# A change to a kernel

A Trainium2 kernel in Tile for eight cores. Each change is traced through the code before it is run; then its result is given, and at the end why.

## The inputs

From the reference program:

~~~python
D_MODEL = 1024
BATCH = 1
SEQ = 1024
DEPTH = 1
CTX_LEN = 256
GRID_W = 64
MIX_WIDTH = D_MODEL
POOL_WIDTH = MIX_WIDTH // 2
POOL_GROUPS = 4
POOL_GROUP_W = POOL_WIDTH // POOL_GROUPS
POOL_WINDOWS = (2, 4, 8, 16)
GLA_WIDTH = MIX_WIDTH - POOL_WIDTH
GLA_HEADS = 4
GLA_DV = GLA_WIDTH // GLA_HEADS
GLA_DK = GLA_DV // 2
GLA_QK = GLA_HEADS * GLA_DK
GATE_RANK = 16
GATE_NORM = 16.0
CHUNK = 32
N_EXPERTS = 16
N_GROUPS = 4
EXPERTS_PER_GROUP = N_EXPERTS // N_GROUPS
TOP_K = 2
D_EXPERT = D_MODEL // 2
MOE_BLOCK = 128
N_MOD = 6
EPS = 1e-6
IN_SPLITS = (POOL_WIDTH, POOL_WIDTH + GLA_QK, POOL_WIDTH + 2 * GLA_QK,
             POOL_WIDTH + 2 * GLA_QK + GLA_WIDTH, POOL_WIDTH + 2 * GLA_QK + 2 * GLA_WIDTH)
IN_WIDTH = IN_SPLITS[-1] + 2 * GATE_RANK
kernel_name = "hybrid_pool_gla_moe_prefix_dit"
_drawn_inputs = setup_float32
def setup_float32(seed: int = 0) -> dict:
    key = jax.random.key(0)
    ks = jax.random.split(key, 22)
    nrm = lambda kk, shape, scale: scale * jax.random.normal(kk, shape, jnp.float32)
    return {
        "x": nrm(ks[0], (BATCH, SEQ, D_MODEL), 1.0),
        "c": nrm(ks[1], (BATCH, D_MODEL), 1.0),
        "ctx": nrm(ks[2], (BATCH, CTX_LEN, D_MODEL), 1.0),
        "c_ctx": nrm(ks[3], (D_MODEL,), 1.0),
        "w_mod": nrm(ks[4], (DEPTH, D_MODEL, N_MOD * D_MODEL), 0.5 * D_MODEL ** -0.5),
        "b_mod": nrm(ks[5], (DEPTH, N_MOD * D_MODEL), 0.02),
        "norm1": 1.0 + nrm(ks[6], (DEPTH, D_MODEL), 0.05),
        "norm2": 1.0 + nrm(ks[7], (DEPTH, D_MODEL), 0.05),
        "w_in": nrm(ks[8], (DEPTH, D_MODEL, IN_WIDTH), D_MODEL ** -0.5),
        "w_gk2": nrm(ks[9], (DEPTH, 2, GATE_RANK, GLA_QK), GATE_RANK ** -0.5),
        "b_gk": nrm(ks[10], (DEPTH, 2, GLA_QK), 0.5),
        "w_pool": nrm(ks[11], (DEPTH, POOL_GROUPS, POOL_GROUP_W, POOL_GROUP_W), POOL_GROUP_W ** -0.5),
        "pool_scale": 1.0 + nrm(ks[12], (DEPTH, POOL_WIDTH), 0.1),
        "gla_gain": 1.0 + nrm(ks[13], (DEPTH, GLA_DV), 0.05),
        "w_out": nrm(ks[14], (DEPTH, MIX_WIDTH, D_MODEL), MIX_WIDTH ** -0.5),
        "w_router": nrm(ks[15], (D_MODEL, N_EXPERTS), D_MODEL ** -0.5),
        "router_bias": nrm(ks[16], (N_EXPERTS,), 0.01),
        "w1": nrm(ks[17], (DEPTH, N_EXPERTS, D_MODEL, D_EXPERT), D_MODEL ** -0.5),
        "w3": nrm(ks[18], (DEPTH, N_EXPERTS, D_MODEL, D_EXPERT), D_MODEL ** -0.5),
        "w2": nrm(ks[19], (DEPTH, N_EXPERTS, D_EXPERT, D_MODEL), D_EXPERT ** -0.5),
        "norm_f": 1.0 + nrm(ks[20], (D_MODEL,), 0.05),
    }
def setup_float32(seed=0):
    import zlib
    import numpy as np
    out = dict(_drawn_inputs(seed))
    spreads = {}
    factors = {'ctx': 4.025, 'c_ctx': 4.714, 'gla_gain': 3.256}
    for name, (base, spread) in spreads.items():
        noise = np.random.default_rng([zlib.crc32(name.encode()), seed]).standard_normal(out[name].shape)
        drawn = base * np.exp(spread * noise) if base else spread * noise
        out[name] = __import__('jax').numpy.asarray(drawn.astype(out[name].dtype))
    for name, factor in factors.items():
        out[name] = (out[name] * factor).astype(out[name].dtype)
    return out
def setup_inputs():
    return {k: jnp.asarray(v).astype(jnp.bfloat16) for k, v in setup_float32(0).items()}
~~~

## The kernel

This version passes the check below. Parts that the changes do not touch are left out, as marked.

~~~python
import numpy as np
import ml_dtypes
from concourse import mybir, bass
from concourse.libnrt import PhysicalAddress, get_dma_mask_from_physical, logical_to_physical_core_id
ALL = ("core_a", "core_b", "hbm")
GRP = [list(range(8))]
BF = mybir.dt.bfloat16
F32 = mybir.dt.float32
I32 = mybir.dt.int32
ENG = (mybir.EngineType.PE, mybir.EngineType.Activation, mybir.EngineType.DVE, mybir.EngineType.Pool, mybir.EngineType.SP)
OP = mybir.AluOpType
AF = mybir.ActivationFunctionType
AX = mybir.AxisListType
CAP = 40
GROUPS = ((0, 16), (16, 16), (32, 8))
NJ = len(GROUPS)
WINDOWS = (2, 4, 8, 16)
BIG = 1e30
def input_shard_spec():
    return {
        "x": (None, ALL, None),
        "ctx": (None, ALL, None),
        "c": (None, ALL),
        "c_ctx": (ALL,),
        "w_mod": (None, ALL, None),
    }
def _box(n, w):
    m = np.zeros((n, n))
    for i in range(n):
        lo, hi = max(i - w // 2, 0), min(i + w - w // 2, n)
        m[lo:hi, i] = 1.0 / (hi - lo)
    return m
def _tables():
    t = np.arange(128)
    s = t[:, None]
    i = t[None, :]
    ident = np.eye(128)
    kt = np.zeros((128, 2, 4, 128))
    qt = np.zeros((128, 2, 128))
# ... lines 40 to 50 left out
    iota = np.tile(1.0 + np.arange(CAP)[None, :], (128, 1)).astype(float)
    early = np.concatenate([ident, np.ones((128, 128))], 1)
    late = np.concatenate([
        kst.reshape(128, -1), kt.reshape(128, -1), qt.reshape(128, -1), mask.reshape(128, -1), iota], 1)
    rows = np.zeros((8, 128, 4, 8, 2))
    cols = np.zeros((128, 5, 128))
    p = np.arange(128)
    for g, w in enumerate(WINDOWS):
        rm, cm = _box(16, w), _box(64, w)
        for a in range(8):
# ... lines 61 to 67 left out
def kernel(tc, ins, outs):
    nc = tc.nc
    V, A, T, G, S = nc.vector, nc.scalar, nc.tensor, nc.gpsimd, nc.sync
# ... lines 71 to 76 left out
    def bc(ap, shape):
        return ap.to_broadcast(shape)
    def after(load, inst):
        tc.add_manual_dep(load.ins, inst.ins.name,
                          mybir.DependencyInfo(mybir.DependencyClass.Sync, mybir.DependencyReason.DATA),
                          reason="load issue order")
    with tc.sbuf_pool(name="rx", bufs=1) as rx, tc.sbuf_pool(name="sb", bufs=1) as sb, \
            tc.sbuf_pool(name="wk", bufs=1) as wk, tc.psum_pool(name="ps", bufs=8) as ps, tc.manual_schedule():
        def bank(shape, dt=F32, name="bank"):
            return ps.tile(shape, dt, tag="b", name=name)
        def warmup(n):
            w = bank([128, 256], name="wb")
            for _ in range(n):
                T.matmul(w[:], ident, early[:], start=True, stop=True)
        def sload(dst, src, eng=None):
            return (eng or S).dma_start(out=dst, in_=src)
        m1g = rx.tile([128, 8, 32], F32, name="m1g")
        m2g = rx.tile([128, 8, 32], F32, name="m2g")
        kvr = rx.tile([128, 8, 2, 2, 33], BF, name="kvr")
        snr = rx.tile([128, 8, 2, 32], BF, name="snr")
        ug = rx.tile([128, 8, 512], BF, name="ug")
        xrecv = [[rx.tile([128, 8, 4 * CAP], BF, name=f"xrecv{e}{i}") for i in range(2)] for e in range(2)]
        yrt = [[rx.tile([8 * n, 1024], BF, name=f"yrecv{i}{c0}") for c0, n in GROUPS] for i in range(2)]
        warm = sb.tile([1, 2], F32, name="warm")
        V.memset(warm[:], 0.0)
        def preload(func, src=None):
            A.activation(warm[:, 1:2], warm[:, 0:1] if src is None else src, func)
        preload(AF.Tanh)
        cp = sb.tile([2, 128], BF, name="cp")
        sload(cp[0:1, :], ins["c"][:, :])
        sload(cp[1:2, :], ins["c_ctx"][:].rearrange("(o p) -> o p", o=1), A)
        wm1 = sb.tile([128, 2048], BF, tag="wm1", name="wm1")
        sload(wm1[:], ins["w_mod"][0, :, 0:2048])
        early = sb.tile([128, 256], BF, name="early")
        sload(early[:], early_d[:, :], A)
        xt = sb.tile([128, 1024], BF, name="xt")
        sload(xt[:], ins["x"][0, :, :])
        ct = sb.tile([32, 1024], BF, name="ct")
        sload(ct[:], ins["ctx"][0, :, :], A)
        ident = early[:, 0:128]
        ones = early[:, 128:256]
        vp = sb.tile([69, 128], BF, name="vp")
        sload(vp[0:48, :], ins["b_mod"][0, :].rearrange("(a p) -> a p", p=128), G)
        sload(vp[48:56, :], ins["norm1"][0, :].rearrange("(a p) -> a p", p=128), G)
        winQK = sb.tile([128, 8, 512], BF, tag="W0", name="winQK")
        def load_win(lo, hi, tag, nm):
            t = winQK[:, :, lo - 512:hi - 512] if tag == "W0" else sb.tile([128, 8, hi - lo], BF, tag=tag, name="win" + nm)
            return t, sload(t[:], ins["w_in"][0, :, lo:hi].rearrange("(k p) f -> p k f", p=128))
# ... lines 125 to 128 left out
        w2g = sb.tile([33, 512], BF, name="w2g")
# ... lines 130 to 133 left out
        late = sb.tile([128, late_np.shape[1]], BF, name="late")
        KST = late[:, 0:256].rearrange("p (d f) -> p d f", d=2)
        KT = late[:, 256:1280].rearrange("p (d f) -> p d f", d=2)
        QT = late[:, 1280:1536].rearrange("p (d f) -> p d f", d=2)
        MASK = late[:, 1536:1792].rearrange("p (d f) -> p d f", d=2)
        TRI = KST[:, 1, :]
        IOTA = late[:, 1792:1792 + CAP]
        mhalf = sb.tile([128, 4], F32, name="mhalf")
        V.memset(mhalf[:], -0.5)
        onesf = sb.tile([128, 128], F32, name="onesf")
        V.memset(onesf[:], 1.0)
        ss = sb.tile([128, 1], F32, name="ss")
        ssc = sb.tile([32, 1], F32, name="ssc")
        rT = sb.tile([33, 160], BF, name="rT")
        V.memset(rT[32:33, :], 1.0)
        mone = sb.tile([128, 1], F32, name="mone")
        V.memset(mone[:], -1.0)
        rp = sb.tile([128, 8], F32, name="rp")
        V.memset(rp[:], -BIG)
        rpg = sb.tile([128, 8], F32, name="rpg")
        V.memset(rpg[:], -BIG)
        gsc = sb.tile([128, 8], F32, name="gsc")
        V.memset(gsc[:], -2.0 * BIG)
        ncap = sb.tile([1, 1], F32, name="ncap")
        V.memset(ncap[:], -float(CAP))
        gates = {}
        wm2 = sb.tile([128, 4096], BF, tag="wm2", name="wm2")
        rowt = sb.tile([128, 64], BF, name="rowt")
        colt = sb.tile([128, 5, 128], BF, name="colt")
        wpool = sb.tile([128, 4, 128], BF, name="wpool")
        wr = sb.tile([128, 8, 16], BF, name="wr")
        rbias = sb.tile([128, 16], BF, name="rbias")
        wouth = [sb.tile([128, 4, 1024], BF, tag=f"og{i}", name=f"wout{i}") for i in range(2)]
        normfb = sb.tile([128, 1024], BF, name="normfb")
# ... lines 168 to 186 left out
        with tc.collective(replica_groups=GRP, sems=9 + 2 * NJ,
# ... lines 188 to 190 left out
            def gather(dst, src_, pat, mode):
                r = free.pop(0)
                inc = cc.remote_dma_broadcast_einops(dst, src_, remote_sem=r, **{mode: pat})
                cc.wait_inc(r, inc, acquire=[dst])
            th0 = wk.tile([2, 128], F32, name="th0")
            A.activation(th0[:], cp[:], AF.Tanh, scale=0.5)
            preload(AF.Softplus, th0[0:1, 0:1])
            cs = wk.tile([2, 128], F32, name="cs")
            V.scalar_tensor_tensor(cs[:], th0[:], 1.0, cp[:], OP.add, OP.mult)
            csb = wk.tile([2, 128], BF, name="csb")
            V.tensor_scalar(csb[:], cs[:], 0.5, None, OP.mult)
            pc = bank([128, 2], F32)
            T.matmul(pc[:], csb[:], ident[0:2, 0:2], start=True, stop=True)
            cT = sb.tile([128, 2], BF, name="cT")
            cTi = V.tensor_copy(cT[:], pc[:])
            pm1 = bank([128, 16, 2])
            for c in range(16):
                T.matmul(pm1[:, c, :], wm1[:, c * 128:(c + 1) * 128], cT[:], start=True, stop=True)
            m1 = sb.tile([128, 32], F32, name="m1")
            m1i = V.tensor_copy(m1[:], pm1[:].rearrange("p a b -> p (a b)"))
            after(gates["m1"], cTi)
            gather(m1g[:], m1[:], "R p f -> S p R f", "repeat")
            def rstd_of(ss, n, width, nm):
                p = ss.shape[0]
                m = wk.tile([p, width], F32, name=nm + "_m")
                V.tensor_scalar(m[:], ss, 1.0 / n, 1e-6, OP.mult, OP.add)
                r = sb.tile([p, width], F32, name=nm)
                G.tensor_tensor(r[:], m[:], mhalf[0:p, 0:width], OP.pow)
                return r
            junk = wk.tile([128, 1024], BF, tag="junk", name="junk")
            A.activation(junk[:], xt[:], AF.Square, accum_out=ss[:, 0:1])
            rsx = rstd_of(ss[:, 0:1], 1024.0, 1, "rsx")
            junk2 = wk.tile([32, 1024], BF, tag="junk2", name="junk2")
            A.activation(junk2[:], ct[:], AF.Square, accum_out=ssc[:])
            rsc = rstd_of(ssc[:], 1024.0, 1, "rsc")
            xn = sb.tile([128, 1024], BF, tag="xn", name="xn")
            V.tensor_scalar(xn[:], xt[:], rsx[:, 0:1], None, OP.mult)
            pv = bank([128, 69], F32)
            T.matmul(pv[:], vp[:], ident[0:69, 0:69], start=True, stop=True)
            vT = sb.tile([128, 69], F32, name="vT")
            V.tensor_copy(vT[:], pv[:])
            bm, n1T, n2T, psT = vT[:, 0:48], vT[:, 48:56], vT[:, 56:64], vT[:, 64:68]
            gT5 = sb.tile([128, 1], F32, name="gT5")
            V.tensor_scalar(gT5[:], vT[:, 68:69], 0.5, None, OP.mult)
            cn = sb.tile([32, 1024], BF, tag="cn", name="cn")
            V.tensor_scalar(cn[:], ct[:], rsc[0:32, 0:1], None, OP.mult)
            warmup(10)
            px = [bank([128, 4, 128], BF, name=f"px{i}") for i in range(2)]
            pcx = bank([128, 8, 32], BF, name="pcx")
            for k in range(8):
                T.transpose(px[k % 2][:, k // 2, 0:128], xn[:, k * 128:(k + 1) * 128], ident)
            for k in range(8):
                T.transpose(pcx[:, k, :], cn[:, k * 128:(k + 1) * 128], ident[0:32, 0:32])
            pxr = bank([128, 8, 128], BF)
            for k in range(8):
                T.transpose(pxr[:, k, :], xt[:, k * 128:(k + 1) * 128], ident)
            warmup(4)
            m1r = wk.tile([128, 16, 2], F32, name="m1r")
            V.tensor_reduce(m1r[:].rearrange("p a b -> p (a b)"), m1g[:].rearrange("p r f -> p f r"), AX.X, OP.add)
            mA = sb.tile([128, 8, 2], F32, name="mA")
            mB = sb.tile([128, 8, 2], F32, name="mB")
            b1 = bc(bm[:, 0:16].rearrange("p (a o) -> p a o", o=1), [128, 16, 2])
            n1p = wk.tile([128, 8, 2], F32, name="n1p")
# ... lines 254 to 257 left out
            hcf = wk.tile([128, 8, 32], F32, tag="junk2", name="hcf")
            V.tensor_tensor(hcf[:], pcx[:], bc(mA[:, :, 1:2], [128, 8, 32]), OP.mult)
            hc_ = sb.tile([128, 8, 32], BF, name="hc_")
            G.tensor_tensor(hc_[:], hcf[:], bc(mB[:, :, 1:2], [128, 8, 32]), OP.add)
            hx = []
            for k in range(8):
                h = sb.tile([128, 128], BF, name=f"hx{k}")
# ... lines 265 to 270 left out
            xT = sb.tile([128, 8, 128], BF, name="xT")
            pr = bank([32, 160])
            for k in range(8):
                T.matmul(pr[:, 0:128], winR[:, k, :], hx[k][:], start=(k == 0), stop=(k == 7), skip_group_check=True)
            for k in range(8):
                T.matmul(pr[:, 128:160], winR[:, k, :], hc_[:, k, :], start=False, stop=(k == 7), skip_group_check=True)
            V.tensor_copy(rT[0:32, :], pr[:])
            V.tensor_copy(xT[:], pxr[:])
            negi = sb.tile([128, 128], BF, name="negi")
            V.tensor_scalar(negi[:], ident, -1.0, None, OP.mult)
            pkvc = bank([128, 6, 32])
            for m in range(2):
# ... lines 283 to 291 left out
            kvs = sb.tile([128, 8, 2, 2, 33], BF, name="kvs")
            kvw = kvs[:].rearrange("p (a q) x d c -> p x d a q c", a=2)
            spx = sb.tile([128, 512], BF, name="spx")
            spc = sb.tile([32, 512], BF, name="spc")
# ... lines 296 to 298 left out
            rowm = sb.tile([128, 64, 64], BF, tag="rowm", name="rowm")
            def rows_of(g):
                G.tensor_tensor(rowm[:, g * 16:g * 16 + 16, :], bc(colt[:, 4:5, 0:64], [128, 16, 64]),
                                bc(rowt[:, g * 16:g * 16 + 16].rearrange("p (a o) -> p a o", o=1), [128, 16, 64]), OP.mult)
# ... lines 303 to 305 left out
            vx = [sb.tile([128, 256], BF, name=f"vx{i}") for i in range(2)]
            pe = [bank([n, 2, 256], name=f"pe{n}") for n in (128, 32)]
            for x_, (sp, n) in enumerate(((spx, 128), (spc, 32))):
                for d in range(2):
                    T.matmul(pe[x_][:, d, :], KST[0:n, d, 0:n], sp[:, d * 256:(d + 1) * 256], start=True, stop=True)
            ptot = bank([128, 2, 4])
            for x_, (sp, n) in enumerate(((spx, 128), (spc, 32))):
                for c4 in range(4):
                    T.matmul(ptot[:, x_, c4:c4 + 1], sp[:, c4 * 128:(c4 + 1) * 128], ones[0:n, 0:1], start=True, stop=True)
            for m in range(4):
                for k in range(8):
                    T.matmul(pkvc[:, 2 + m, :], winV[:, k, m * 128:m * 128 + 128], hc_[:, k, :], start=(k == 0), stop=(k == 7))
            kvcT = sb.tile([128, 6, 32], BF, name="kvcT")
            eks = []
            for x_, n in enumerate((128, 32)):
                ek = wk.tile([n, 2, 256], BF, tag=("ea0", "ek1")[x_], name=f"ek{x_}")
# ... lines 322 to 326 left out
            khx = wk.tile([128, 2, 256], BF, tag="ea1", name="khx")
# ... lines 328 to 333 left out
            for m in range(6):
                T.transpose(pkt[:, m, :] if m < 2 else pvt[:, m - 2, :], kvcT[:, m, :], ident)
            vc = sb.tile([32, 512], BF, name="vc")
            khc = wk.tile([32, 2, 256], BF, tag="kh1", name="khc")
            V.tensor_copy(vx[0][:], pvx[0][:])
            A.copy(vc[:], pvt[:].rearrange("p a f -> p (a f)"))
            V.tensor_tensor(khc[:], eks[1][:], bc(pkt[:].rearrange("p (o a) f -> p o (a f)", o=1), [32, 2, 256]), OP.mult)
            def vsl(h):
                return vx[h // 2][:, (h % 2) * 128:(h % 2) * 128 + 128]
            def state(x_, a):
                pk = bank([128, 2, 128], name="pk")
                for d in range(2):
                    for par in range(2):
                        h = a * 2 + par
                        kh_ = (khx, khc)[x_]
                        T.matmul(pk[64 * par:64 * par + 64, d, :], kh_[:, d, h * 64:h * 64 + 64],
                                 vsl(h) if x_ == 0 else vc[:, h * 128:(h + 1) * 128], start=True, stop=True)
                dst = kvs[:, a * 4:a * 4 + 4, x_, :, 0:32].rearrange("p q d c -> p d q c")
                sr = pk[:].rearrange("p d (q c) -> p d q c", c=32)
                return V.tensor_copy(dst, sr) if a == 0 else A.copy(dst, sr)
            state(0, 0)
            for k in range(8):
# ... lines 356 to 363 left out
            for c4 in range(4):
# ... lines 365 to 370 left out
                ea = wk.tile([128, 4, 128], BF, name=f"ea{c4}")
                eb = wk.tile([128, 2, 128], BF, name=f"eb{c4}")
# ... lines 373 to 376 left out
            qkT = [sb.tile([128, 2, 128], BF, name=f"qkT{i}") for i in range(2)]
            qT, kT = qkT
            def qk(i):
                for m in range(2):
                    for k in range(8):
                        T.matmul(pqk[i][:, m, :], winQK[:, k, (2 * i + m) * 128:(2 * i + m) * 128 + 128], hx[k][:], start=(k == 0), stop=(k == 7))
                A.activation(qkT[i][:], pqk[i][:], AF.Copy, scale=(0.125, 1.0)[i])
# ... lines 384 to 387 left out
            u = sb.tile([128, 512], BF, name="u")
            A.copy(u[:], pu[:])
            qk(0)
            kts = [sb.tile([128, 4, 128], BF, tag=f"kt{c4}", name=f"kt{c4}") for c4 in range(4)]
            qts = [sb.tile([128, 2, 128], BF, name=f"qt{c4}") for c4 in range(4)]
            def key(c4, eng):
                eng.tensor_tensor(kts[c4][:], eas[c4][0][:], bc(kT[:, c4 % 2:c4 % 2 + 1, :], [128, 4, 128]), OP.mult)
# ... lines 395 to 397 left out
            af = sb.tile([128, 8, 4], F32, name="af")
            V.tensor_copy(af[:], kvr[:].rearrange("p r x d c -> p r (x d) c")[:, :, :, 32])
            sst_ = [[sb.tile([128, 32], F32, name=f"st{d}{i}") for i in range(2)] for d in range(2)]
            sns = sb.tile([128, 8, 2, 32], BF, name="sns")
            sf = sb.tile([128, 2, 8, 32], F32, name="sf")
            def chain_step(d, o, p_, a_, kv_):
                V.scalar_tensor_tensor(o, p_, a_, kv_, OP.mult, OP.add)
# ... lines 405 to 421 left out
            tick = sb.tile([1, 1], F32, name="tick")
# ... lines 423 to 430 left out
            thg = wk.tile([128, 512], F32, tag="f2k", name="thg")
            A.activation(thg[:], pg[:], AF.Tanh, scale=0.5)
            sTs = {}
            for d in range(2):
                for par in range(2):
# ... lines 436 to 441 left out
                    sT = sb.tile([128, 2, 128], BF, name=f"sT{d}{par}")
                    V.tensor_tensor(sT[:], pp[:], bc(MASK[:, d:d + 1, :], [128, 2, 128]), OP.mult)
                    sTs[d, par] = sT
            sg = wk.tile([128, 512], F32, tag="f2k2", name="sg")
            V.scalar_tensor_tensor(sg[:], thg[:], 1.0, pg[:], OP.add, OP.mult)
            po = [bank([128, 2, 128], name="po0"), bank([128, 2, 128], name="po1")]
            for par in range(2):
                for pair in range(2):
                    h = pair * 2 + par
                    for d in range(2):
                        T.matmul(po[par][:, pair, :], sTs[d, par][:, pair, :], vsl(h),
                                 start=(d == 0 and pair == 0), stop=False, skip_group_check=True)
            for par in range(2):
                for pair in range(2):
                    for d in range(2):
                        T.matmul(po[par][:, pair, :], qts[d * 2 + pair][64 * par:64 * par + 64, 1, :],
                                 snr[64 * par:64 * par + 64, pair * 4:pair * 4 + 4, d, :], start=False, stop=(d == 1), skip_group_check=True)
            sso = sb.tile([128, 4], F32, name="sso")
            for par in range(2):
                for pair in range(2):
                    jk = wk.tile([128, 128], BF, name="jk")
# ... lines 463 to 470 left out
            pr1 = sb.tile([128, 4, 128], BF, name="pr1")
            after(gates[1, 0], A.copy(pr1[:], ppool[:]))
            pm2 = bank([128, 32])
            for c in range(32):
                T.matmul(pm2[:, c:c + 1], wm2[:, c * 128:(c + 1) * 128], cT[:, 0:1], start=True, stop=True)
            m2 = sb.tile([128, 32], F32, name="m2")
            A.copy(m2[:], pm2[:])
            gather(m2g[:], m2[:], "R p f -> S p R f", "repeat")
            gl = sb.tile([128, 4, 128], BF, name="gl")
# ... lines 480 to 484 left out
            for g in range(4):
                T.matmul(pp2[:, g, :], u[:, g * 128:(g + 1) * 128], negi[:], start=True, stop=False)
                T.matmul(pp2[:, g, :], pr1[:, g, :], colt[:, g, :], start=False, stop=True)
            pl = sb.tile([128, 4, 128], BF, name="pl")
            V.tensor_copy(pl[:], pp2[:])
            mixP = sb.tile([128, 4, 128], BF, name="mixP")
            mixG = sb.tile([128, 4, 128], BF, name="mixG")
            pgl = bank([128, 4, 128], BF)
            for h in range(4):
                T.transpose(pgl[:, h, :], gl[:, h, :], ident)
            V.tensor_scalar(mixG[:], pgl[:], gT5[:, 0:1], None, OP.mult)
            pm = bank([128, 4, 128])
            for g in range(4):
                T.matmul(pm[:, g, :], wpool[:, g, :], pl[:, g, :], start=True, stop=True)
            V.tensor_tensor(mixP[:], pm[:], bc(psT.rearrange("p (a o) -> p a o", o=1), [128, 4, 128]), OP.mult)
            warmup(8)
            m2v = sb.tile([128, 32], F32, name="m2v")
            V.tensor_reduce(m2v[:], m2g[:].rearrange("p r f -> p f r"), AX.X, OP.add)
            G.tensor_tensor(m2v[:], m2v[:], bm[:, 16:48], OP.add)
            gx1, sx2, gx2 = m2v[:, 0:8], m2v[:, 8:16], m2v[:, 24:32]
            A2 = sb.tile([128, 8], F32, name="A2")
            G.tensor_tensor(A2[:], m2v[:, 16:24], n2T, OP.mult)
            G.tensor_tensor(A2[:], A2[:], n2T, OP.add)
            wr2 = sb.tile([128, 8, 16], F32, name="wr2")
            G.tensor_tensor(wr2[:], wr[:], bc(A2[:].rearrange("p (k o) -> p k o", o=1), [128, 8, 16]), OP.mult)
            lbt = wk.tile([128, 8, 16], F32, name="lbt")
            G.tensor_tensor(lbt[:], wr[:], bc(sx2.rearrange("p (k o) -> p k o", o=1), [128, 8, 16]), OP.mult)
            gd = wk.tile([128, 8, 128], BF, tag="junk", name="gd")
            G.tensor_tensor(gd[:], bc(ident.rearrange("p (o f) -> p o f", o=1), [128, 8, 128]),
                            bc(gx2.rearrange("p (k o) -> p k o", o=1), [128, 8, 128]), OP.mult)
            rb5 = sb.tile([128, 4, 4], F32, name="rb5")
            V.tensor_scalar(rb5[:].rearrange("p a b -> p (a b)"), rbias[:], 0.5, None, OP.add)
            py = [bank([128, 4, 128], name="py0"), bank([128, 4, 128], name="py1")]
            def project(half, cs):
                mx = (mixP, mixG)[half]
                for dch in range(8):
                    for c in cs:
                        T.matmul(py[dch // 4][:, dch % 4, :], wouth[half][:, c, dch * 128:(dch + 1) * 128], mx[:, c, :],
                                 start=(half == 0 and c == 0 and dch % 4 == 0), stop=(half == 1 and c == 3), skip_group_check=True)
            preload(AF.Silu, gl[0:1, 0, 0:1])
            w13s, w2s = [], []
            def load_expert(e, dsts, who):
                lds = [sload(t[:], ins[nm][0, bass.ds(who, 1), :, :].rearrange("o (k p) f -> p (o k) f", p=128))
                       for t, nm in zip(dsts, ("w1", "w3", "w2"))]
                return lds[0]
            def expert_tiles(e, nm):
                return [sb.tile([128, 8, 512], BF, tag=("W0", "W1", "W2", "W3")[2 * e + i], name=f"{nm}up{e}{i}") for i in range(2)] + \
                    [sb.tile([128, 4, 1024], BF, tag=("wm2", "rowm")[e], name=f"{nm}dn{e}")]
            def own_expert(e):
                t = expert_tiles(e, "own")
                w13s.extend(t[0:2])
                w2s.append(t[2])
                return load_expert(e, t, pid * 2 + e)
            own_expert(0)
            project(0, range(4))
            project(1, range(2))
            lbs = sb.tile([128, 16], F32, name="lbs")
            V.tensor_reduce(lbs[:], lbt[:].rearrange("p k e -> p e k"), AX.X, OP.add)
            plb = bank([128, 16])
            T.matmul(plb[:], onesf[:], lbs[:], start=True, stop=True)
            lb = sb.tile([128, 16], F32, name="lb")
            A.copy(lb[:], plb[:])
            project(1, range(2, 4))
            x2T = [wk.tile([128, 4, 128], F32, tag=("f2k", "f2k2")[i], name=f"x2T{i}") for i in range(2)]
            sq = [sb.tile([128, 4, 128], BF, tag="xn", name="sq0"), sb.tile([128, 4, 128], BF, tag="cn", name="sq1")]
            x2b = [sb.tile([128, 4, 128], BF, name=f"x2b{i}") for i in range(2)]
            for dch in range(8):
                V.scalar_tensor_tensor(x2T[dch // 4][:, dch % 4, :], py[dch // 4][:, dch % 4, :], gx1[:, dch:dch + 1], xT[:, dch, :], OP.mult, OP.add)
            A.activation(sq[0][:], x2T[0][:], AF.Square)
            for q in range(2):
                A.activation(sq[1][:, 2 * q:2 * q + 2, :], x2T[1][:, 2 * q:2 * q + 2, :], AF.Square)
            for hf in range(2):
                A.copy(x2b[hf][:], x2T[hf][:])
            plg = bank([128, 16])
            pss = bank([128, 1])
            def logits(ks):
                for k in ks:
                    T.matmul(plg[:], x2T[k // 4][:, k % 4, :], wr2[:, k, :], start=(k == 0), stop=(k == 7))
            def sums(ks):
                for k in ks:
                    T.matmul(pss[:], sq[k // 4][:, k % 4, :], ones[:, 0:1], start=(k == 0), stop=(k == 7))
            logits(range(4))
            sums(range(4))
            logits(range(4, 6))
            sums(range(4, 8))
            logits(range(6, 8))
            rs2 = rstd_of(pss[:], 1024.0, 1, "rs2")
            x2n = [sb.tile([128, 512], BF, name=f"x2n{i}") for i in range(2)]
            pxt = [bank([128, 512], BF, name=f"pxt{i}") for i in range(2)]
            for k in range(8):
                T.transpose(pxt[k // 4][:, (k % 4) * 128:(k % 4 + 1) * 128], x2b[k // 4][:, k % 4, :], ident)
            z = wk.tile([128, 16], F32, name="z")
            V.scalar_tensor_tensor(z[:], plg[:], rs2[:, 0:1], lb[:], OP.mult, OP.add)
            s0 = wk.tile([128, 4, 4], F32, name="s0")
            A.activation(s0[:].rearrange("p a b -> p (a b)"), z[:], AF.Tanh, scale=0.5)
            for hf in range(2):
                A.activation(x2n[hf][:], pxt[hf][:], AF.Copy, scale=rs2[:, 0:1])
            sbz = sb.tile([128, 4, 4], F32, name="sbz")
            V.scalar_tensor_tensor(sbz[:], s0[:], 0.5, rb5[:], OP.mult, OP.add)
            prs = wk.tile([128, 4, 6], F32, name="prs")
            V.tensor_tensor(prs[:, :, 0:3], sbz[:, :, 0:3], sbz[:, :, 1:4], OP.add)
            V.tensor_tensor(prs[:, :, 3:5], sbz[:, :, 0:2], sbz[:, :, 2:4], OP.add)
            V.tensor_tensor(prs[:, :, 5:6], sbz[:, :, 0:1], sbz[:, :, 3:4], OP.add)
            V.tensor_reduce(gsc[:, 0:4], prs[:], AX.X, OP.max)
            V.tensor_reduce(rpg[:, 0:1], prs[:], AX.XY, OP.max)
            gew = wk.tile([128, 8], F32, name="gew")
            V.match_replace(gew[:], rpg[:], gsc[:], BIG)
            gm = wk.tile([128, 4, 1], F32, name="gm")
            V.tensor_scalar(gm[:, :, 0], gew[:, 0:4], 0.5 * BIG, -BIG, OP.is_le, OP.mult)
            gs = wk.tile([128, 4, 1], F32, name="gs")
            V.tensor_scalar(gs[:, :, 0], gew[:, 0:4], 0.5 * BIG, None, OP.is_gt)
            v16 = wk.tile([128, 4, 4], F32, name="v16")
            V.tensor_tensor(v16[:], sbz[:], bc(gm[:], [128, 4, 4]), OP.add)
            m8 = wk.tile([128, 8], F32, name="m8")
            V.max(m8[:], v16[:].rearrange("p a b -> p (a b)"))
            V.tensor_copy(rp[:, 0:2], m8[:, 0:2])
            vr = wk.tile([128, 4, 4], F32, name="vr")
            V.match_replace(vr[:].rearrange("p a b -> p (a b)"), rp[:], v16[:].rearrange("p a b -> p (a b)"), BIG)
            sel = sb.tile([128, 4, 4], BF, name="sel")
            V.scalar_tensor_tensor(sel[:], vr[:], 0.5 * BIG, bc(gs[:], [128, 4, 4]), OP.is_gt, OP.mult)
            self_ = sel[:].rearrange("p a b -> p (a b)")
            warmup(16)
            ppos = bank([128, 16])
            T.matmul(ppos[:], TRI, self_, start=True, stop=True)
            pcnt = bank([1, 16])
            T.matmul(pcnt[:], ones[:, 0:1], self_, start=True, stop=True)
            posm = sb.tile([128, 16], BF, name="posm")
            V.scalar_tensor_tensor(posm[:], ppos[:], 1.0, self_, OP.add, OP.mult)
            P = [sb.tile([128, 8, CAP], BF, tag=f"kt{e}", name=f"P{e}") for e in range(2)]
            def slots(e):
                V.tensor_tensor(P[e][:], bc(IOTA.rearrange("p (o f) -> p o f", o=1), [128, 8, CAP]),
                                bc(posm[:].rearrange("p (r e o) -> p e r o", e=2, o=1)[:, e], [128, 8, CAP]), OP.is_equal)
            slots(0)
            s1_ = wk.tile([128, 16], F32, name="s1_")
            G.tensor_scalar(s1_[:], s0[:].rearrange("p a b -> p (a b)"), 0.5, 0.5, OP.mult, OP.add)
            wsel = sb.tile([128, 16], F32, name="wsel")
            G.tensor_tensor(wsel[:], s1_[:], self_, OP.mult)
            wsum = wk.tile([128, 1], F32, name="wsum")
            wjk = wk.tile([128, 16], BF, name="wjk")
            A.activation(wjk[:], wsel[:], AF.Copy, accum_out=wsum[:])
            wn = sb.tile([128, 16], BF, name="wn")
            wrec = wk.tile([128, 1], F32, name="wrec")
            G.tensor_tensor(wrec[:], wsum[:], mone[:], OP.pow)
            G.tensor_tensor(wn[:], wsel[:], bc(wrec[:], [128, 16]), OP.mult)
            cnti = sb.tile([1, 17], I32, name="cnti")
            over = wk.tile([1, 17], F32, name="over")
            A.copy(cnti[:, 0:16], pcnt[:])
            A.activation(over[:, 0:16], pcnt[:], AF.Relu, bias=ncap[:], accum_out=over[:, 16:17])
            A.copy(cnti[:, 16:17], over[:, 16:17])
            warmup(5)
            xsend = [[sb.tile([128, 8, 4 * CAP], BF, name=f"xsend{e}{i}") for i in range(2)] for e in range(2)]
            for e in range(2):
                for hf in range(2):
                    for kk in range(4):
                        k = hf * 4 + kk
                        pd = bank([128, 8, CAP])
                        T.matmul(pd[:].rearrange("p a b -> p (a b)"), x2n[hf][:, kk * 128:(kk + 1) * 128],
                                 P[e][:].rearrange("p e f -> p (e f)"), start=True, stop=True)
                        dst = xsend[e][hf][:, :, kk * CAP:(kk + 1) * CAP]
                        if k % 2 == 0:
                            V.tensor_scalar(dst, pd[:], A2[:, k:k + 1], sx2[:, k:k + 1], OP.mult, OP.add)
                        else:
                            xi = A.activation(dst, pd[:], AF.Identity, bias=sx2[:, k:k + 1], scale=A2[:, k:k + 1])
                    if e == 0 and hf == 0:
                        slots(1)
                    gather(xrecv[e][hf][:], xsend[e][hf][:], "R p S f -> S p R f", "rearrange")
            gx2b = sb.tile([128, 1024], BF, tag="wm1", name="gx2b")
            for hf in range(2):
                pgb = bank([128, 512])
                T.matmul(pgb[:], ones, gd[:, hf * 4:hf * 4 + 4, :].rearrange("p a f -> p (a f)"), start=True, stop=True)
                A.copy(gx2b[:, hf * 512:(hf + 1) * 512], pgb[:])
            warmup(12)
            after(own_expert(1), xi)
            sload(normfb[:], ins["norm_f"][:].rearrange("(o e) -> o e", o=1).to_broadcast([128, 1024]))
            Pw = []
            for e_ in range(2):
                for j, (c0, n) in enumerate(GROUPS):
                    pw = sb.tile([128, 8, n], BF, name=f"Pw{e_}{j}")
                    V.tensor_tensor(pw[:], P[e_][:, :, c0:c0 + n],
                                    bc(wn[:].rearrange("p (r e a) -> p e r a", e=2, a=1)[:, e_], [128, 8, n]), OP.mult)
                    Pw.append(pw)
            PTt = sb.tile([128, 2, NJ, 128], BF, name="PTt")
            PT = [PTt[0:8 * n, e_, j, :] for e_ in range(2) for j, (c0, n) in enumerate(GROUPS)]
            og = [sb.tile([128, 8, 512], BF, tag=f"og{i}", name=f"og{i}") for i in range(2)]
            for i in range(2):
                G.memset(og[i][:], 0.0)
            for e in range(2):
                xe = [xrecv[e][hf][:].rearrange("p r (k c) -> p k r c", k=4) for hf in range(2)]
                hTt = [sb.tile([128, 4, 8, n], BF, name=f"hTt{e}{c0}") for c0, n in GROUPS]
                hb = {}
                def up(hc, ks):
                    if hc not in hb:
                        hb[hc] = (bank([128, 8, CAP], name="p1"), bank([128, 8, CAP], name="p3"))
                    for i in range(2):
                        for k in ks:
                            T.matmul(hb[hc][i][:], w13s[2 * e + i][:, k, hc * 128:(hc + 1) * 128], xe[k // 4][:, k % 4],
                                     start=(k == 0), stop=(k == 7))
                ahead = 3 if e == 0 else 0
                for hc in range(ahead):
                    up(hc, range(4))
                if e == 0:
                    ppt = bank([128, 2, NJ, 128], BF, name="ppt")
                    for e_ in range(2):
                        for j, (c0, n) in enumerate(GROUPS):
                            T.transpose(ppt[0:8 * n, e_, j, :], Pw[e_ * NJ + j][:].rearrange("p r a -> p (r a)"), ident)
                    A.copy(PTt[:, :, 0:2, :], ppt[:, :, 0:2, :])
                    A.copy(PTt[0:64, :, 2, :], ppt[0:64, :, 2, :])
                for hc in range(4):
                    up(hc, range(4 if hc < ahead else 0, 8))
                    p1, p3 = hb[hc]
                    s1 = wk.tile([128, 8, CAP], BF, name=f"s1{hc % 2}")
                    A.activation(s1[:], p1[:], AF.Silu)
                    for j, (c0, n) in enumerate(GROUPS):
                        V.tensor_tensor(hTt[j][:, hc], s1[:, :, c0:c0 + n], p3[:, :, c0:c0 + n], OP.mult)
                for j, (c0, n) in enumerate(GROUPS):
                    ysend = sb.tile([8 * n, 1024], BF, tag=f"ys{j}", name=f"ysend{e}{j}")
                    for hf in range(2):
                        pyy = bank([8 * n, 512])
                        for hc in range(4):
                            T.matmul(pyy[:], hTt[j][:, hc].rearrange("p r a -> p (r a)"), w2s[e][:, hc, hf * 512:(hf + 1) * 512], start=(hc == 0), stop=(hc == 3))
                        V.tensor_tensor(ysend[:, hf * 512:(hf + 1) * 512], pyy[:], gx2b[0:8 * n, hf * 512:(hf + 1) * 512], OP.mult)
                    gather(yrt[e][j][:], ysend[:], "R (S a) f -> S (R a) f", "rearrange")
            p3s = [bank([128, 512], name="p3a"), bank([128, 512], name="p3b")]
            def back(e, j):
                for hf in range(2):
                    T.matmul(p3s[hf][:], PT[e * NJ + j], yrt[e][j][:, hf * 512:(hf + 1) * 512],
                             start=(e == 0 and j == 0), stop=(e == 1 and j == NJ - 1), skip_group_check=True)
            for e in range(2):
                for j in range(NJ - e):
                    back(e, j)
            ov = nc.values_load(cnti[0:1, 16:17], engines=ENG, min_val=0, max_val=2048)
            with tc.If(ov > 0):
                ovw = wk.tile([128, 16], F32, name="ovw")
                bk = [bank([128, 512], name=f"bk{i}") for i in range(4)]
                V.scalar_tensor_tensor(ovw[:], posm[:], float(CAP), wn[:], OP.is_gt, OP.mult)
                xo = sb.tile([128, 8, 128], BF, tag="xn", name="xo")
                for k in range(8):
                    pt = bk[k % 4][:, 0:128]
                    T.matmul(pt, x2n[k // 4][:, (k % 4) * 128:(k % 4 + 1) * 128], ident, start=True, stop=True)
                    V.tensor_scalar(xo[:, k, :], pt, A2[:, k:k + 1], sx2[:, k:k + 1], OP.mult, OP.add)
                with tc.For_i(0, 16, 1) as ei:
                    ce = nc.values_load(cnti[0:1, bass.ds(ei, 1)], engines=ENG, min_val=0, max_val=128)
                    with tc.If(ce > CAP):
                        far = expert_tiles(1, "far")
                        load_expert(1, far, ei)
                        colb = wk.tile([128, 128], BF, tag="jk", name="colb")
                        V.tensor_scalar(colb[:], ones, ovw[:, bass.ds(ei, 1)], None, OP.mult)
                        prow = bk[2][:, 0:128]
                        T.matmul(prow, colb[:], ident, start=True, stop=True)
                        row = sb.tile([128, 128], F32, tag="rows", name="row")
                        V.tensor_copy(row[:], prow)
                        ho = sb.tile([128, 4, 128], BF, tag="cn", name="ho")
                        for hc in range(4):
                            q1, q3 = (bk[i][:, 0:128] for i in range(2))
                            for q_, w_ in ((q1, far[0]), (q3, far[1])):
                                for k in range(8):
                                    T.matmul(q_, w_[:, k, hc * 128:(hc + 1) * 128], xo[:, k, :], start=(k == 0), stop=(k == 7))
                            so = wk.tile([128, 128], F32, tag="so", name="so")
                            A.activation(so[:], q1, AF.Silu)
                            V.tensor_tensor(so[:], so[:], row[:], OP.mult)
                            V.tensor_tensor(ho[:, hc, :], so[:], q3, OP.mult)
                        for dch in range(8):
                            qy = bk[2 + dch % 2][:, 0:128]
                            for hc in range(4):
                                T.matmul(qy, far[2][:, hc, dch * 128:(dch + 1) * 128], ho[:, hc, :], start=(hc == 0), stop=(hc == 3))
                            xd = x2T[dch // 4][:, dch % 4, :]
                            V.scalar_tensor_tensor(xd, qy, gx2[:, dch:dch + 1], xd, OP.mult, OP.add)
                for hf in range(2):
                    A.copy(x2b[hf][:], x2T[hf][:])
        with tc.collective(replica_groups=GRP, shared_outs=[og[0][:], og[1][:]], sems=2, stream="fin") as cc:
            ssf = sb.tile([128, 2], F32, name="ssf")
            pn = [wk.tile([128, 512], F32, tag="f2k", name="pn0"), wk.tile([128, 512], F32, tag="f2k2", name="pn1")]
            for hf in range(2):
                for k in range(4):
                    T.matmul(p3s[hf][:, k * 128:(k + 1) * 128], x2b[hf][:, k, :], ident, start=False, stop=False, skip_group_check=True)
            back(1, NJ - 1)
            for hf in range(2):
                jf = wk.tile([128, 512], BF, tag=("junk", "junk2")[hf], name=f"jf{hf}")
                A.activation(jf[:], p3s[hf][:], AF.Square, accum_out=ssf[:, hf:hf + 1])
                V.tensor_tensor(pn[1 - hf][:], p3s[1 - hf][:], normfb[:, (1 - hf) * 512:(2 - hf) * 512], OP.mult)
            sst = sb.tile([128, 1], F32, name="sst")
            V.tensor_tensor(sst[:], ssf[:, 0:1], ssf[:, 1:2], OP.add)
            rsf = rstd_of(sst[:], 1024.0, 1, "rsf")
            ot = [sb.tile([128, 512], BF, name=f"ot{i}") for i in range(2)]
            V.tensor_scalar(ot[0][:], pn[0][:], rsf[:, 0:1], None, OP.mult)
            A.activation(ot[1][:], pn[1][:], AF.Copy, scale=rsf[:, 0:1])
            for arm in tc.SwitchCoreId([mybir.EngineType.Pool]):
                rank = arm.logical % 8
                base = arm.logical - rank
                def phys(q):
                    return logical_to_physical_core_id(base + q, arm.node_id_4)
                me = int(arm) % 128
                if rank == 0:
                    cc.wait_entry_barrier(synchronizes=[])
                    n = sum(bin(get_dma_mask_from_physical(phys(q), me)).count("1") for q in range(1, 8))
                    for i in range(2):
                        cc.wait_inc(cc.sems[i], n, acquire=[og[i][:]], expected_ns=1500)
                else:
                    pa = PhysicalAddress.from_phys(phys(0), node_id=arm.node_id_4)
                    for i in range(2):
                        cc.remote_dma(og[i][:, rank, :], ot[i][:], remote_sem=cc.sems[i], pid=pa.pnc, routing_id=pa.rid,
                                      dma_engine_mask=get_dma_mask_from_physical(me, phys(0)))
        ov = out[0, :, :].rearrange("(r p) f -> p r f", p=128)
        for i, eng in enumerate((S, A)):
            eng.dma_start(out=ov[:, 0, i * 512:(i + 1) * 512], in_=ot[i][:])
        for i, eng in enumerate((S, A)):
            eng.dma_start(out=ov[:, 1:8, i * 512:(i + 1) * 512], in_=og[i][:, 1:8, :])
~~~

## The check

Each version is built for the chip and then run in the instruction-level simulator with its race detector on. The run must end, and the outputs must be finite and agree with the reference within bounds. A version can fail by a data race, a semaphore race, a deadlock, NaN or inf, wrong values, a read of memory that it has not written, or a refusal by the build. The simulator fills memory that was never written with NaN and refuses most reads of bytes that still belong to an earlier tile. Tile gives a tile its slot at its first write; tiles of one tag take their slots in the order in which the code first writes them, while other ready work may be reordered; a deadlock over slots is found when the kernel is built.

## Change 1, to the kernel above

~~~diff
--- before.py
+++ after.py
@@ -648,12 +648,6 @@
                     if e == 0 and hf == 0:
                         slots(1)
                     gather(xrecv[e][hf][:], xsend[e][hf][:], "R p S f -> S p R f", "rearrange")
-            gx2b = sb.tile([128, 1024], BF, tag="wm1", name="gx2b")
-            for hf in range(2):
-                pgb = bank([128, 512])
-                T.matmul(pgb[:], ones, gd[:, hf * 4:hf * 4 + 4, :].rearrange("p a f -> p (a f)"), start=True, stop=True)
-                A.copy(gx2b[:, hf * 512:(hf + 1) * 512], pgb[:])
-            warmup(12)
             after(own_expert(1), xi)
             sload(normfb[:], ins["norm_f"][:].rearrange("(o e) -> o e", o=1).to_broadcast([128, 1024]))
             Pw = []
@@ -665,6 +659,10 @@
                     Pw.append(pw)
             PTt = sb.tile([128, 2, NJ, 128], BF, name="PTt")
             PT = [PTt[0:8 * n, e_, j, :] for e_ in range(2) for j, (c0, n) in enumerate(GROUPS)]
+            p3s = [bank([128, 512], name="p3a"), bank([128, 512], name="p3b")]
+            for hf in range(2):
+                for k in range(4):
+                    T.matmul(p3s[hf][:, k * 128:(k + 1) * 128], x2b[hf][:, k, :], ident, start=(k == 0), stop=False, skip_group_check=True)
             og = [sb.tile([128, 8, 512], BF, tag=f"og{i}", name=f"og{i}") for i in range(2)]
             for i in range(2):
                 G.memset(og[i][:], 0.0)
@@ -682,15 +680,20 @@
                 ahead = 3 if e == 0 else 0
                 for hc in range(ahead):
                     up(hc, range(4))
-                if e == 0:
-                    ppt = bank([128, 2, NJ, 128], BF, name="ppt")
-                    for e_ in range(2):
-                        for j, (c0, n) in enumerate(GROUPS):
-                            T.transpose(ppt[0:8 * n, e_, j, :], Pw[e_ * NJ + j][:].rearrange("p r a -> p (r a)"), ident)
-                    A.copy(PTt[:, :, 0:2, :], ppt[:, :, 0:2, :])
-                    A.copy(PTt[0:64, :, 2, :], ppt[0:64, :, 2, :])
                 for hc in range(4):
                     up(hc, range(4 if hc < ahead else 0, 8))
+                    if e == 0 and hc == 1:
+                        ppt = bank([128, 2, NJ, 128], BF, name="ppt")
+                        for e_ in range(2):
+                            for j, (c0, n) in enumerate(GROUPS):
+                                T.transpose(ppt[0:8 * n, e_, j, :], Pw[e_ * NJ + j][:].rearrange("p r a -> p (r a)"), ident)
+                        A.copy(PTt[:, :, 0:2, :], ppt[:, :, 0:2, :])
+                        A.copy(PTt[0:64, :, 2, :], ppt[0:64, :, 2, :])
+                    gx2b = sb.tile([128, 1024], BF, tag="wm1", name="gx2b")
+                    for hf in range(2):
+                        pgb = bank([128, 512])
+                        T.matmul(pgb[:], ones, gd[:, hf * 4:hf * 4 + 4, :].rearrange("p a f -> p (a f)"), start=True, stop=True)
+                        A.copy(gx2b[:, hf * 512:(hf + 1) * 512], pgb[:])
                     p1, p3 = hb[hc]
                     s1 = wk.tile([128, 8, CAP], BF, name=f"s1{hc % 2}")
                     A.activation(s1[:], p1[:], AF.Silu)
@@ -704,11 +707,10 @@
                             T.matmul(pyy[:], hTt[j][:, hc].rearrange("p r a -> p (r a)"), w2s[e][:, hc, hf * 512:(hf + 1) * 512], start=(hc == 0), stop=(hc == 3))
                         V.tensor_tensor(ysend[:, hf * 512:(hf + 1) * 512], pyy[:], gx2b[0:8 * n, hf * 512:(hf + 1) * 512], OP.mult)
                     gather(yrt[e][j][:], ysend[:], "R (S a) f -> S (R a) f", "rearrange")
-            p3s = [bank([128, 512], name="p3a"), bank([128, 512], name="p3b")]
             def back(e, j):
                 for hf in range(2):
                     T.matmul(p3s[hf][:], PT[e * NJ + j], yrt[e][j][:, hf * 512:(hf + 1) * 512],
-                             start=(e == 0 and j == 0), stop=(e == 1 and j == NJ - 1), skip_group_check=True)
+                             start=False, stop=(e == 1 and j == NJ - 1), skip_group_check=True)
             for e in range(2):
                 for j in range(NJ - e):
                     back(e, j)
@@ -722,6 +724,8 @@
                     pt = bk[k % 4][:, 0:128]
                     T.matmul(pt, x2n[k // 4][:, (k % 4) * 128:(k % 4 + 1) * 128], ident, start=True, stop=True)
                     V.tensor_scalar(xo[:, k, :], pt, A2[:, k:k + 1], sx2[:, k:k + 1], OP.mult, OP.add)
+                for hf in range(2):
+                    V.memset(x2T[hf][:], 0.0)
                 with tc.For_i(0, 16, 1) as ei:
                     ce = nc.values_load(cnti[0:1, bass.ds(ei, 1)], engines=ENG, min_val=0, max_val=128)
                     with tc.If(ce > CAP):
@@ -751,12 +755,12 @@
                             V.scalar_tensor_tensor(xd, qy, gx2[:, dch:dch + 1], xd, OP.mult, OP.add)
                 for hf in range(2):
                     A.copy(x2b[hf][:], x2T[hf][:])
+                for hf in range(2):
+                    for k in range(4):
+                        T.matmul(p3s[hf][:, k * 128:(k + 1) * 128], x2b[hf][:, k, :], ident, start=False, stop=False, skip_group_check=True)
         with tc.collective(replica_groups=GRP, shared_outs=[og[0][:], og[1][:]], sems=2, stream="fin") as cc:
             ssf = sb.tile([128, 2], F32, name="ssf")
             pn = [wk.tile([128, 512], F32, tag="f2k", name="pn0"), wk.tile([128, 512], F32, tag="f2k2", name="pn1")]
-            for hf in range(2):
-                for k in range(4):
-                    T.matmul(p3s[hf][:, k * 128:(k + 1) * 128], x2b[hf][:, k, :], ident, start=False, stop=False, skip_group_check=True)
             back(1, NJ - 1)
             for hf in range(2):
                 jf = wk.tile([128, 512], BF, tag=("junk", "junk2")[hf], name=f"jf{hf}")
~~~

### Trace

1. The hunks, in order.
 - Hunk 1 removes the single build of `gx2b` (tag `wm1`, two `pgb` banks, two ACT copies) and `warmup(12)`.
 - Hunk 2 creates `p3s` (two banks of tag `b`) before the expert loop. It writes x2b through `ident` into them with `start=(k == 0)`.
 - Hunk 3 moves `ppt` (one bank) to `e == 0 and hc == 1`. It also places the `gx2b` build, with two `pgb` banks, in the body of `for hc in range(4)`, for both e and ahead of the readers of `p1` and `p3`.
 - Hunk 4 drops the later `p3s` creation, and `back` now uses `start=False`.
 - Hunk 5 zeroes `x2T` in the overflow branch.
 - Hunk 6 adds the overflow x2b to `p3s` inside the `If` and removes the residual matmuls from the final block.

2. Hunk 1. `warmup(12)` only wrote a scratch bank that nothing read, so no wait of consequence goes with it. `gx2b` is read only by the `ysend` multiply. In the new text every trip of hc writes `gx2b` before that multiply, and the Python name then holds the hc = 3 tile. Its two 512-column halves cover all 1024 columns. Written before read: closed.

3. Hunk 2, accumulation bits. For hf = 0, k = 0 issues `start=True` on columns 0:128 of bank p3a. By the Trainium skill's PSUM page this clears the bits of the whole 2 KiB bank over the written quadrants. Then k = 1, 2 and 3 write columns 128:256, 256:384 and 384:512 without start, find clear bits and overwrite. After k = 3 every column is set. `back(0, 0)` adds over all 512 columns, and so do all later calls. p3b is a separate bank and behaves the same. No second `start=True` reaches either bank. The residual value is sound.

4. Operands of hunk 2. `x2b[hf][:, k, :]` is [128,128] BF and was written by `A.copy(x2b[hf][:], x2T[hf][:])` well before. The output is 128 fp32 columns inside one bank. Legal.

5. Hunk 3, tag `wm1` with one slot. Could reallocating `gx2b` eight times block? The tiles of e = 0, hc = 0..2 have no readers and are released once written. The tile of e = 0, hc = 3 is read by the e = 0 `ysend` multiplies, and all of these stand in the code before e = 1, hc = 0. So the SBUF slot itself makes no cycle. `gd` (tag `junk`) now lives until e = 1, hc = 3, and the next `junk` user, `jf`, comes later still.

6. Hunk 3, PSUM banks. The pool is `tc.psum_pool(name="ps", bufs=8)` and every bank has the tag `b`. Earlier tiles such as `pd` have readers already placed before this point, so they drain. Count at e = 0:
 - p3a and p3b are live until the final `jf` and `pn` reads: 2.
 - `ahead = 3`: `up(0, range(4))` takes p1 and p3 (4 live), `up(1, range(4))` makes 6, `up(2, range(4))` makes 8.
 - hc = 0: `up(0, range(4, 8))` finds hb[0] and takes none. The count stays at 8.
 - Next is `pgb = bank([128, 512])` and its first write. That is a ninth tile with no free slot.

7. Which tile could give up a slot for that `pgb`? p3a and p3b cannot, because `back` writes them later. hb[1] and hb[2] still need their k = 4..7 matmuls, which stand after `pgb` on PE. Only hb[0] is complete. Its readers are `A.activation(s1[:], p1[:], AF.Silu)` and the three `V.tensor_tensor(hTt[j][:, hc], s1..., p3...)`. Both are written after the `gx2b` block.

8. Follow the engines in code order.
 - PE stops at the `pgb` matmul until hb[0]'s p1 or p3 is released.
 - ACT's next instruction is `A.copy(gx2b[:, 0:512], pgb[:])`, which needs that matmul.
 - The Silu that would release p1 stands behind that copy on ACT. The same skill page calls the ScalarE queue strict FIFO.
 - VectorE's reads of p3 need s1 from the Silu.

 The cycle is pgb matmul → release of p1 or p3 → Silu → copy of pgb → pgb matmul.

9. Can reordering open it? The Silu depends only on completed p1 data, so a scheduler free to lift ready work could hoist it ahead of the copy; p1 would then free and `pgb` could start. The kernel, however, opens its pools with `tc.manual_schedule()`, which points to the written order being kept within each engine. In that order the cycle has no exit. The remaining doubt is how strict that mode is.

10. The other trips, for comparison. At e = 0, hc = 1, if hb[0] were gone, the live banks would be p3s 2, hb[1] and hb[2] 4, `ppt` 1, making 7; a `pgb` then makes 8 and the second follows release. In e = 1 there is no run-ahead: p3s 2, one pair 2, `pgb` 2. Hence only the first trip oversubscribes. Previously the peak in this region was 6 + `ppt` = 7, with `p3s` created afterwards.

11. Hunks 4 to 6. `back(1, NJ-1)` still carries the stop flag, last in order. In the overflow branch `V.memset(x2T[hf][:], 0.0)` leaves only the expert increments in x2T. They are copied into x2b and added to `p3s`, which already holds the residual, so it is not counted twice. The x2b rewrite follows its earlier PE read through a tracked dependency. The branch holds bk 4 + p3s 2 = 6 banks. The numbers agree.

12. Weighing. The arithmetic and the SBUF tags hold up. The one serious fault is the ninth bank demanded at e = 0, hc = 0 before the readers of hb[0]. Kept in written order, it is a slot cycle that the build should report before any run. Only a scheduler that hoists the Silu would let the version through, with correct values. The forecast is a deadlock.

Verdict before the run: it deadlocks (chance of passing: 13 in 100).

### Result

The version deadlocked.

~~~text
concourse.bass_interp.DeadlockException: Deadlock detected!
Tile bank_1215 (needed by I-1216, InstMatmult from kernel.py::695) is waiting for a slot of tag 'b' of pool 'ps' (bufs=8); all of that tag's slots are held by p1_1176, p1_1186, p1_1196, p3_1177, p3_1187, p3_1197, p3a_1159, p3b_1160.
If the tiles on a line above must be live at the same time, raise bufs= for their tag or give some of them another tag.
Core 0, ins I-1217, InstTensorCopy from kernel.py::696 deadlocked waiting for instruction I-1216, InstMatmult from kernel.py::695 to complete in instruction I-1217
Core 0, ins I-1219, InstMatmult from kernel.py::695 deadlocked waiting for instruction I-1216, InstMatmult from kernel.py::695 to start in instruction I-1219
Core 0, ins I-1220, InstTensorCopy from kernel.py::696 deadlocked waiting for instruction I-1219, InstMatmult from kernel.py::695 to complete in instruction I-1220
Core 0, ins I-1220, InstTensorCopy from kernel.py::696 deadlocked waiting for instruction I-1217, InstTensorCopy from kernel.py::696 to start in instruction I-1220
Core 0, ins I-1222, InstActivation from kernel.py::699 deadlocked waiting for instruction I-1220, InstTensorCopy from kernel.py::696 to start in instruction I-1222
Core 0, ins I-1223, InstTensorTensor from kernel.py::701 deadlocked waiting for instruction I-1222, InstActivation from kernel.py::699 to complete in instruction I-1223
Core 0, ins I-1224, InstTensorTensor from kernel.py::701 deadlocked waiting for instruction I-1222, InstActivation from kernel.py::699 to complete in instruction I-1224
Core 0, ins I-1224, InstTensorTensor from kernel.py::701 deadlocked waiting for instruction I-1223, InstTensorTensor from kernel.py::701 to start in instruction I-1224
Core 0, ins I-1225, InstTensorTensor from kernel.py::701 deadlocked w
~~~

## Trying a fix

Step 8 found the cycle: bank_1215 for I-1216 (line 695) lacks a slot, and Silu I-1222 (699) waits behind copies I-1217 and I-1220 (696). The eight holders match step 6. The build must run once, after pair 0's readers; the existing hc == 1 guard gives that.

~~~diff
--- before.py
+++ after.py
@@ -690,9 +690,9 @@
                         A.copy(PTt[:, :, 0:2, :], ppt[:, :, 0:2, :])
                         A.copy(PTt[0:64, :, 2, :], ppt[0:64, :, 2, :])
-                    gx2b = sb.tile([128, 1024], BF, tag="wm1", name="gx2b")
-                    for hf in range(2):
-                        pgb = bank([128, 512])
-                        T.matmul(pgb[:], ones, gd[:, hf * 4:hf * 4 + 4, :].rearrange("p a f -> p (a f)"), start=True, stop=True)
-                        A.copy(gx2b[:, hf * 512:(hf + 1) * 512], pgb[:])
+                        gx2b = sb.tile([128, 1024], BF, tag="wm1", name="gx2b")
+                        for hf in range(2):
+                            pgb = bank([128, 512])
+                            T.matmul(pgb[:], ones, gd[:, hf * 4:hf * 4 + 4, :].rearrange("p a f -> p (a f)"), start=True, stop=True)
+                            A.copy(gx2b[:, hf * 512:(hf + 1) * 512], pgb[:])
                     p1, p3 = hb[hc]
                     s1 = wk.tile([128, 8, CAP], BF, name=f"s1{hc % 2}")
~~~

At hc = 1 pair 0 has been read, so p3s, pairs 1 and 2 and ppt hold seven banks. The first pgb is the eighth; the second takes ppt's slot, whose copies stand earlier on ACT. One gx2b serves both experts and precedes every ysend multiply. The run-ahead with p3s fills exactly eight banks, so an unreleased earlier bank would block it. A hidden fault in the residual or overflow accumulation remains the smaller risk. Chance of passing: 89 in 100.

The patched version passed the check.

The run confirms that the guarded build closes the slot cycle and that the accumulation stays within bounds; the patched version was not run on a chip. It cures the fault for the check and gives up only seven redundant builds. "The build must run once, after pair 0's readers" is too strong: a repeated build behind each trip's readers, or one build before the run-ahead, would also avoid the cycle.

## Why change 1 failed

A tile waits for a free slot of its tag, and in written order an instruction also waits for the one before it on its engine to start; the message shows both waits. Before the change, `p3s` was made after the expert loop and `gx2b` was built before the run-ahead, so the three pairs and `ppt` held seven banks.

On a chip. The build stops while the instructions are being ordered, so no program exists and nothing reaches a chip.

The trace in hindsight. Steps 6 to 8 decided it.

Step 9 left open how strictly `tc.manual_schedule()` keeps the written order. The message settles it for this build: the Silu waits for the second `gx2b` copy to start and was not lifted over it.

Step 10's count for hc = 1 also holds: 2 + 4 + `ppt` + one `pgb` = 8, and the patched version builds there. It keeps the lines that steps 3 and 11 judged and passed the check, although nothing printed shows whether a core took the overflow branch in that run.

To carry over. When a scratch PSUM tile is moved into a loop that runs ahead, or long-lived accumulators are created earlier, count the live tiles of its tag at each trip. Where no slot is free, check that some holder's last use does not itself wait, through data or through the written order of its engine, on the new tile's first write.
